# A change to a kernel

A Trainium2 kernel in Tile. Each change is traced through the code before it is run; then its result is given, and at the end why.

## The inputs

From the reference program:

~~~python
D_MODEL = 1024
BATCH = 1
SEQ = 512
DEPTH = 2
GRID_W = 64
CTX_LEN = 256
EPS = 1e-6
N_REC = (DEPTH + 1) // 2
N_ATT = DEPTH // 2
A_HEADS = 4
A_KEY = 128
A_VAL = D_MODEL // (2 * A_HEADS)
A_QK = A_HEADS * A_KEY
A_V = A_HEADS * A_VAL
B_HEADS = 4
B_VAL = D_MODEL // (2 * B_HEADS)
B_KEY = B_VAL // 2
B_QK = B_HEADS * B_KEY
B_V = B_HEADS * B_VAL
B_GATE_RANK = 16
GLA_GATE_NORM = 16.0
LA_CHUNK = 32
REC_WIDTHS = (A_QK, A_QK, A_QK, A_V, A_V, B_QK, B_QK, B_V, B_GATE_RANK, B_GATE_RANK, B_V)
REC_IN = sum(REC_WIDTHS)
REC_OUT = A_V + B_V
C_HEAD_DIM = 64
C_HEADS = D_MODEL // C_HEAD_DIM
C_KV_HEADS = 4
C_Q = C_HEADS * C_HEAD_DIM
C_KV = C_KV_HEADS * C_HEAD_DIM
WINDOW = 128
ATT_BLOCK = 128
ROPE_BASE = 10000.0
FFN_HIDDEN = -(-(8 * D_MODEL) // (3 * 256)) * 256
kernel_name = 'hybrid_hgrn2_gla_swa_dit_block'
_drawn_inputs = setup_inputs
def setup_inputs(seed: int = 0) -> dict:
    key = jax.random.key(seed)
    ks = jax.random.split(key, 19)
    def nrm(k, shape, fan_in, gain=1.0):
        return jax.random.normal(k, shape, jnp.float32) * (gain * fan_in ** -0.5)
    return {
        'x': jax.random.normal(ks[0], (BATCH, SEQ, D_MODEL), jnp.float32),
        'c': jax.random.normal(ks[1], (BATCH, D_MODEL), jnp.float32),
        'ctx': jax.random.normal(ks[2], (BATCH, CTX_LEN, D_MODEL), jnp.float32),
        'c_ctx': jax.random.normal(ks[3], (D_MODEL,), jnp.float32),
        'ada_w': nrm(ks[4], (DEPTH, D_MODEL, 6 * D_MODEL), D_MODEL, 0.5),
        'ada_b': 0.02 * jax.random.normal(ks[5], (DEPTH, 6 * D_MODEL), jnp.float32),
        'norm_g': 1.0 + 0.05 * jax.random.normal(ks[6], (DEPTH, 4, D_MODEL), jnp.float32),
        'rec_w_in': nrm(ks[7], (N_REC, D_MODEL, REC_IN), D_MODEL),
        'rec_w_out': nrm(ks[8], (N_REC, REC_OUT, D_MODEL), REC_OUT),
        'rec_lb_logits': 0.5 * jax.random.normal(ks[9], (N_REC + 1, 2, A_QK), jnp.float32),
        'rec_w_g2': nrm(ks[10], (N_REC, 2, B_GATE_RANK, B_QK), B_GATE_RANK),
        'rec_b_g2': 0.1 * jax.random.normal(ks[11], (N_REC, 2, B_QK), jnp.float32),
        'rec_gn_a': 1.0 + 0.05 * jax.random.normal(ks[12], (N_REC, A_VAL), jnp.float32),
        'rec_gn_b': 1.0 + 0.05 * jax.random.normal(ks[13], (N_REC, B_VAL), jnp.float32),
        'att_w_qkv': nrm(ks[14], (N_ATT, D_MODEL, C_Q + 2 * C_KV), D_MODEL),
        'att_w_o': nrm(ks[15], (N_ATT, C_Q, D_MODEL), C_Q),
        'att_sink': 0.5 * jax.random.normal(ks[16], (N_ATT, C_HEADS), jnp.float32),
        'ffn_w_in': nrm(ks[17], (DEPTH, D_MODEL, 2 * FFN_HIDDEN), D_MODEL),
        'ffn_w_out': nrm(ks[18], (DEPTH, FFN_HIDDEN, D_MODEL), FFN_HIDDEN),
    }
def setup_inputs(seed=0):
    import zlib
    import numpy as np
    out = dict(_drawn_inputs(seed))
    spreads = {}
    factors = {'rec_lb_logits': 6.447,
     'rec_b_g2': 5.602,
     'rec_gn_a': 5.418,
     'rec_gn_b': 5.057,
     'att_sink': 8.0}
    for name, (base, spread) in spreads.items():
        noise = np.random.default_rng([zlib.crc32(name.encode()), seed]).standard_normal(out[name].shape)
        drawn = base * np.exp(spread * noise) if base else spread * noise
        out[name] = __import__('jax').numpy.asarray(drawn.astype(out[name].dtype))
    for name, factor in factors.items():
        out[name] = (out[name] * factor).astype(out[name].dtype)
    return out
~~~

## The kernel

This version passes the check below. Parts that the changes do not touch are left out, as marked.

~~~python
from contextlib import ExitStack
import numpy as np
import concourse.bass as bass
import concourse.tile as tile
from concourse import mybir
from concourse._compat import with_exitstack
from concourse.tile_scheduler_rust import get_on_chip_tiles_read_by_instruction as tiles_read
from concourse.tile_scheduler_rust import get_on_chip_tiles_written_by_instruction as tiles_written
F32 = mybir.dt.float32
F32R = mybir.dt.float32r
U8 = mybir.dt.uint8
AF = mybir.ActivationFunctionType
# ... lines 13 to 15 left out
P = 128
KD = 8
NT_L, NT_C = 512, 256
CH = 64
HID = 22
# ... lines 21 to 37 left out
def block_kernel(ctx, tc, plan, xT, cT, vecs, w2, cst, atm, rope, ada, rec_a, rec_v, rec_g, rec_o, qk_w, v_w, wo_w, ff_in, ff_out, out):
    nc = tc.nc
    mm = nc.tensor.matmul
    base = ctx.enter_context(tc.tile_pool(name="base", bufs=1))
    wp = ctx.enter_context(tc.tile_pool(name="wp", bufs=1))
    up = ctx.enter_context(tc.tile_pool(name="up", bufs=1))
    state = {"pools": [], "n": 0}
    def uid(s):
        state["n"] += 1
        return f"{s}{state['n']}"
# ... lines 48 to 50 left out
    def ut(shape, dt=F32, name="u"):
        return slot(up, "u", shape, dt, name)
    hpool = {}
    def ht(shape, name):
        if hpool.get("n", 0) > 0:
            hpool["n"] -= 1
            return slot(hpool["p"], "h", shape, F32R, name)
        return ut(shape, F32R, name=name)
    NH2 = SLOTS["h"]
    HS = (slice(0, 256), slice(256, 512))
    SPL = 6
    DV, DY = True, False
    WB = 3
    WS = 2
# ... lines 65 to 81 left out
    SL, SC = Stream("l", NT_L), Stream("c", NT_C)
# ... lines 83 to 91 left out
    cfg = {"hi": "p", "lo": "d", "n": 0, "pri": 0, "evp": 150, "ll": False}
    def wload(src, n):
        with ExitStack() as es:
            if cfg["pri"]:
                es.enter_context(tc.high_priority(offset=cfg["pri"]))
            raw = wp.tile([P, 1024], F32, name=uid("raw"), tag="raw", bufs=WB + 1)
            nc.sync.dma_start(out=raw[:, :n], in_=src)
            hi = wp.tile([P, 1024], F32R, name=uid("whi"), tag="whi", bufs=WB)
            lo = wp.tile([P, 1024], F32R, name=uid("wlo"), tag="wlo", bufs=WB)
            q = cfg["n"]
            cfg["n"] += 1
            if cfg["hi"][q % len(cfg["hi"])] == "p":
                nc.gpsimd.tensor_scalar(hi[:, :n], raw[:, :n], 1.0, 0.0, ALU.mult, ALU.add)
            else:
                nc.scalar.copy(hi[:, :n], raw[:, :n])
            (nc.gpsimd if cfg["lo"][q % len(cfg["lo"])] == "p" else nc.vector).tensor_sub(
                lo[:, :n], raw[:, :n], hi[:, :n].bitcast(F32))
        return hi, lo
    def whold(src, n=1024):
        out_ = []
        with ExitStack() as es:
            if cfg["pri"]:
                es.enter_context(tc.high_priority(offset=cfg["pri"]))
            raw = wp.tile([P, 1024], F32, name=uid("raw"), tag="raw", bufs=WB + 1)
            nc.sync.dma_start(out=raw[:, :n], in_=src)
            for i in range(0, n, 512):
                w = min(512, n - i)
                c = slice(i, i + w)
                hi, lo = ht([P, 512], "kwh")[:, :w], ht([P, 512], "kwl")[:, :w]
# ... lines 121 to 126 left out
                (nc.gpsimd if cfg["lo"][q % len(cfg["lo"])] == "p" else nc.vector).tensor_sub(lo, raw[:, c], hi.bitcast(F32))
                out_.append((hi, lo))
        return out_
    def wparts(src, n, key, hold):
        if hold is None:
            return [wload(src, n) + (n // 128,)]
        if key not in hold:
            hold[key] = [(hi, lo, min(4, (n - 512 * i) // 128)) for i, (hi, lo) in enumerate(whold(src, n))]
        return hold[key]
    def gemm_a(ps, wparts, ahi, alo, st, sl=slice(None)):
        acc3(ps, wparts, [(ch(ahi, st, k)[:, sl], ch(alo, st, k)[:, sl]) for k in range(sum(w[2] for w in wparts))])
    def acc3(ps_, wparts, act):
        ws = [(hi[:, j * 128 : (j + 1) * 128], lo[:, j * 128 : (j + 1) * 128]) for hi, lo, nk in wparts for j in range(nk)]
        q = []
        for (wh, wl), (ah, al) in zip(ws, act):
            q += [(wh, ah), (wl, ah)] if cfg["ll"] else [(wh, ah), (wh, al), (wl, ah)]
        if cfg["ll"]:
            q += [(wh, al) for (wh, _), (_, al) in zip(ws, act)]
        for i, (a, b) in enumerate(q):
            mm(ps_, a, b, start=(i == 0), stop=(i == len(q) - 1))
    def gemm_b(ps, whalves, ahi, alo, st, tt):
        t = slice(tt * 128, (tt + 1) * 128)
        kp = KD // len(whalves)
        for k in range(KD):
            hi, lo = whalves[k // kp]
# ... lines 152 to 159 left out
    def ps(tag, shape=(P, 512)):
        c = PC[tag]
        if c in SLOTS:
            return slot(pmm, c, list(shape), F32, "ps_" + tag)
        return pmm.tile(list(shape), F32, name=uid("ps_" + tag), tag=tag, bufs=PB[tag])
# ... lines 165 to 174 left out
    def psg():
        t = rr["tags"][rr["i"] % len(rr["tags"])]
        rr["i"] += 1
        return ps(t)
# ... lines 179 to 183 left out
    def ada_gen(l, parts, dst, hfs=(0, 1)):
# ... lines 185 to 192 left out
        for i, (part, hf) in enumerate(prods):
            for q in range(4):
                for j in range(2):
                    raw = arx[0]()
# ... lines 197 to 209 left out
        for i, (part, hf) in enumerate(prods):
# ... lines 211 to 218 left out
        for hf in [slice(4 * h, 4 * h + 4) for h in hfs]:
# ... lines 220 to 225 left out
    class Acc:
        def __init__(self, st, dve=False):
# ... lines 228 to 233 left out
        def add(self, src, sl, sv=None, own=False):
# ... lines 235 to 257 left out
    def rstd_bc(acc, sl):
        st = acc.st
        n = (sl.stop - sl.start) // P
        with ExitStack() as es:
            if 0:
                es.enter_context(tc.high_priority(offset=0))
            pst = ps("tr")
            for i in range(n):
                t0 = sl.start + i * 128
                src = [t[:, r, t0 : t0 + 128] for t, s_ in zip(acc.t, acc.seen) for r in range(st.r) if (t0, r) in s_]
                src += [t[:, r, t0 - a.start : t0 - a.start + 128] for t, a in acc.extra if a.start <= t0 < a.stop
                        for r in range(t.shape[1])]
                for q, v in enumerate(src):
                    mm(pst[:, i : i + 1], v, ones, start=(q == 0), stop=(q == len(src) - 1))
            sd = sm(4, "sd")
            nc.scalar.activation(sd[:, :n], pst[:, :n], AF.Sqrt, bias=epsc, scale=1.0 / 1024.0)
            rs = sm(4, "rs")
            nc.vector.reciprocal(rs[:, :n], sd[:, :n])
            bc = ps("tr")
            for i in range(n):
                mm(bc[:, i * 128 : (i + 1) * 128], rs[:, i : i + 1].to_broadcast([P, P]), ident, start=True, stop=True)
        return bc[:, : n * P].unsqueeze(1).to_broadcast([P, st.r, n * P])
# ... lines 280 to 282 left out
    def full(st):
        return slice(0, st.nt)
    def sumsq(tiles, st):
        a = Acc(st)
        for t in tiles:
            a.add(t, full(st))
        return a
    def norm_mod(tiles, acc, G, sh, j, u, sl, st=None):
        if acc is not None:
            st = acc.st
            bc = rstd_bc(acc, sl)
            yield
        late = []
        key = uid("nm") if 1 else None
        def low(i, t):
            if acc is None and 0:
                follow(key, nc.vector.tensor_sub(u[1][i][:, :, sl], t, u[0][i][:, :, sl].bitcast(F32)))
                return
            for r in range(st.r):
                k = i * st.r + r
                follow(key, nc.vector.scalar_tensor_tensor(u[1][i][:, r, sl], t[:, r, :], sh[:, j, k : k + 1],
                                                           u[0][i][:, r, sl].bitcast(F32), ALU.add, ALU.subtract))
        for i in range(st.ntile):
            t = ut([P, st.r, st.nt], name="nt")[:, :, sl] if acc is not None else tiles[i][:, :, sl]
            for r in range(st.r):
                k = i * st.r + r
                g_ = G[:, j, k : k + 1]
                if acc is not None:
                    follow(key, nc.vector.scalar_tensor_tensor(t[:, r, :], tiles[i][:, r, sl], g_, bc[:, r, :],
                                                               ALU.mult, ALU.mult))
                elif 0:
                    nc.scalar.activation(t[:, r, :], t[:, r, :], AF.Identity, bias=sh[:, j, k : k + 1], scale=g_)
                    continue
                else:
                    follow(key, nc.vector.tensor_scalar(t[:, r, :], t[:, r, :], g_, None, ALU.mult))
                nc.scalar.activation(u[0][i][:, r, sl], t[:, r, :], AF.Identity, bias=sh[:, j, k : k + 1])
            if acc is None and 0:
                nc.scalar.copy(u[0][i][:, :, sl], t)
            late.append((i, t))
            if len(late) > 1:
                low(*late.pop(0))
            yield
        for v_ in late:
            low(*v_)
        yield
    def residual(tiles, ys, yacc, gg, j, xacc, sl, pat=""):
        st = yacc.st
        bc = rstd_bc(yacc, sl)
        key = uid("res") if 1 else None
        yield
        for i in range(st.ntile):
            y = ys[i][:, :, sl]
            p_ = pat and pat[i] == "p"
            if p_:
                for r in range(st.r):
                    k = i * st.r + r
                    follow(key, nc.vector.scalar_tensor_tensor(y[:, r, :], y[:, r, :], gg[:, j, k : k + 1], bc[:, r, :],
                                                               ALU.mult, ALU.mult))
                follow(key, nc.gpsimd.tensor_add(tiles[i][:, :, sl], tiles[i][:, :, sl], y))
            else:
                follow(key, nc.vector.tensor_mul(y, y, bc))
            for r in range(0 if p_ else st.r):
                k = i * st.r + r
                follow(key, nc.vector.scalar_tensor_tensor(tiles[i][:, r, sl], y[:, r, :], gg[:, j, k : k + 1],
                                                    tiles[i][:, r, sl], ALU.mult, ALU.add))
            if xacc is not None:
                xacc.add(tiles[i][:, :, sl], sl, None, i >= st.ntile - 0)
            yield
    def new_u(st, alloc=None):
        return tuple([(alloc or ut)([P, st.r, st.nt], F32R, name="u" + n_) for _ in range(st.ntile)] for n_ in "hl")
    def evac_y(st, m, p_, ys, yacc, sl):
        with tc.high_priority(offset=cfg["evp"]):
            nc.scalar.copy(ch(ys, st, m)[:, sl], p_)
            yacc.add(p_, sl, m % st.r, m >= KD - 0)
    def new_ys(st, name="y"):
        return [ut([P, st.r, st.nt], name=name) for _ in range(st.ntile)]
    def proj_out(st, src, nparts, a, ys, yacc, ms, sl):
        n = sl.stop - sl.start
        for m in ms:
            parts = []
            for q in range(nparts):
                s_, w = src(m, q)
                hi, lo = wload(s_, w)
                parts.append((hi, lo, w // 128))
            p_ = psg()[:, :n]
            gemm_a(p_, parts, a[0], a[1], st, sl)
            evac_y(st, m, p_, ys, yacc, sl)
# ... lines 370 to 383 stand in the diff
            s = ut([P, st.nt], name="fs")[:, :n]
            with tc.high_priority(offset=cfg["evp"]):
                nc.scalar.activation(s, pg[0], AF.Silu)
                nc.vector.tensor_mul(s, s, pg[1])
# ... lines 388 to 536 stand in the diff
        for m in ms:
            parts = []
            for a in range(0, nk, 8):
                b = min(nk, a + 8)
                parts += wparts(ff_out[l, m, :, (k0 + a) * 128 : (k0 + b) * 128], (b - a) * 128, (m, a),
                                hold if m in keep else None)
            p_ = psg()[:, :n]
            gemm_a(p_, parts, h[0], h[1], SL, sl)
            y = ys[m][:, 0, sl]
            with tc.high_priority(offset=150):
                if first:
                    nc.scalar.copy(y, p_)
                else:
                    nc.vector.tensor_add(y, y, p_)
                if last:
                    yacc.add(y, sl, 0, m >= KD - 0)
            yield
    def ffn_src(l):
        def src(m, q):
            a, b = (0, 1024, 2048, 2816)[q : q + 2]
            return ff_out[l, m, :, a:b], b - a
        return src
    def ffn_out(st, l, h, ys, yacc, ms, sl):
        return proj_out(st, ffn_src(l), 3, h, ys, yacc, ms, sl)
# ... lines 561 to 567 stand in the diff
                pass
    def seq(*gens):
        for g in gens:
            yield from g
    def call(f):
        f()
        yield
    def merge(main, side, ratio):
        acc = 0.0
        for _ in main:
            acc += ratio
            while acc >= 1.0:
                acc -= 1.0
                next(side, None)
            yield
        yield from side
    lbm, lb, oml = (base.tile([P, 8], F32, name=n) for n in ("lbm", "lb", "oml"))
    e0, e1 = base.tile([P, 8], F32, name="lbe0"), base.tile([P, 8], F32, name="lbe1")
    nc.vector.tensor_max(lbm, vec("lb0"), vec("lb1"))
    nc.vector.tensor_sub(e0, vec("lb0"), lbm)
    nc.vector.tensor_sub(e1, vec("lb1"), lbm)
    nc.scalar.activation(e0, e0, AF.Exp)
    nc.scalar.activation(e1, e1, AF.Exp)
    nc.vector.tensor_add(e1, e0, e1)
    nc.vector.reciprocal(e1, e1)
    nc.vector.tensor_mul(lb, e0, e1)
    nc.vector.tensor_scalar(oml, lb, -1.0, 1.0, ALU.mult, ALU.add)
    V0 = ExitStack()
    gp = V0.enter_context(tc.tile_pool(name="gp", bufs=1))
    nx = [NX]
    def xt(shape, dt, name):
        if nx[0] > 0:
            nx[0] -= 1
            return gp.tile(shape, dt, name=uid(name), tag="ux", bufs=NX)
        return ut(shape, dt, name=name)
    FC, FL = full(SC), full(SL)
    ada0 = {}
    G1 = None
    uc = new_u(SC)
    if 0:
        arx[0] = lambda: gp.tile([P, 512], F32, name=uid("ar"), tag="ux", bufs=NX)
    ul = new_u(SL, xt)
    xl0, xl0n = [], []
    def pre_lat():
        xl0.extend(load_x(SL, xT))
        a_ = sumsq(xl0, SL)
        yield
        if 1:
            bc = rstd_bc(a_, FL)
            for i in range(SL.ntile):
                t = ut([P, 1, 512], name="nt")
                nc.vector.tensor_mul(t, xl0[i], bc)
                xl0n.append(t)
                yield
        else:
            xl0n.append(a_)
    XE = 0
    adat[0] = "mm"
# ... lines 626 to 629 left out
    bc0 = rstd_bc(xca, FC)
# ... lines 631 to 635 left out
    if 1:
        drain(ada_gen(0, (1, 0), ada0, (0,)))
        G1 = scale_vec(ada0[1], ng(0, 0), True, None, (0,))
        if XE == 1:
            drain(pre_lat())
        adat[0] = "mm"
        drain(ada_gen(0, (1, 0), ada0, (1,)))
        scale_vec(ada0[1], ng(0, 0), True, G1, (1,))
    else:
        if XE == 1:
            drain(pre_lat())
        drain(ada_gen(0, (1, 0), ada0))
        G1 = scale_vec(ada0[1], ng(0, 0), True)
# ... lines 649 to 655 left out
    drain(norm_mod(xcn, None, G1, ada0[0], 1, uc, FC, st=SC))
# ... lines 657 to 672 left out
    H = (slice(0, 64), slice(64, 128))
# ... lines 674 to 677 left out
    def proj_one(st, idx, u):
        hi, lo = wload(rec_a[idx], 1024)
        p_ = psg()[:, : st.nt]
# ... lines 681 to 700 left out
        for st in (SC, SL):
# ... lines 702 to 741 left out
        for hf in range(2):
# ... lines 743 to 753 left out
        p_ = proj_one(st, 16, u)
        with tc.high_priority(offset=cfg["evp"]):
# ... lines 756 to 828 left out
    def kv_of(kT, v, c):
        kv = ps("kv")
        lo = 64 * (c % 2)
# ... lines 832 to 845 left out
        return gp.tile([P, 4, CH], F32, name=uid("T"), tag="T", bufs=6)
# ... lines 847 to 857 left out
        nc.scalar.activation(ss, ss, AF.Sqrt, bias=epsc, scale=1.0 / 128.0)
# ... lines 859 to 861 left out
    def gla_a(st):
# ... lines 863 to 867 left out
        T = [None] * npair
        ob = [None] * npair
        ss = base.tile([P, npair, 4], F32, name=uid("oss"), tag=f"oss{st.name}", bufs=2)
        for d in (1, 0):
# ... lines 872 to 905 left out
            R = carry.get(("A", d), (None,))[0]
            for tt in range(npair) if d == 0 else range(npair - 1, -1, -1):
# ... lines 908 to 916 left out
                for s in (0, 1) if d == 0 else (1, 0):
# ... lines 918 to 921 left out
                    if not (is_l and c == (n - 1 if d == 0 else 0)):
                        kv3 = kv_of(kT, f.vA, c)
                        R = ut([P, 4, 128], name="R")
# ... lines 925 to 964 left out
    def gla_b_feat(st):
# ... lines 966 to 1005 left out
        f0, f1 = H
# ... lines 1007 to 1018 left out
    def gla_b(st):
# ... lines 1020 to 1023 left out
        f0, f1 = H
# ... lines 1025 to 1048 left out
        for tt in range(npair):
            T = [new_t(), new_t()]
# ... lines 1051 to 1053 left out
            for c in (2 * tt, 2 * tt + 1):
# ... lines 1055 to 1058 left out
                else:
                    s_ = ut([P, 4, 128], name="SBf")
# ... lines 1061 to 1085 left out
    def gate_y(st, g, y):
# ... lines 1087 to 1093 left out
        for tt in range(st.ntok):
# ... lines 1095 to 1100 left out
            for h in range(4):
                hs, ts_ = slice(h * 128, (h + 1) * 128), slice(tt * 128, (tt + 1) * 128)
                yh, yl = ch(y[0], st, g * 4 + h)[:, ts_], ch(y[1], st, g * 4 + h)[:, ts_]
                nc.scalar.copy(yh, tr[:, hs])
                nc.vector.tensor_sub(yl, tr[:, hs], yh.bitcast(F32))
            yield
    def rec_out(st, y, ys, yacc):
        gn = vec("gn")
        for m in range(KD):
            raw = wp.tile([P, 1024], F32, name=uid("raw"), tag="raw", bufs=WB + 1)
            nc.sync.dma_start(out=raw, in_=rec_o[m])
            hi = wp.tile([P, 1024], F32R, name=uid("whi"), tag="whi", bufs=WB)
            lo = wp.tile([P, 1024], F32R, name=uid("wlo"), tag="wlo", bufs=WB)
            for g in range(2):
                s = slice(g * 512, (g + 1) * 512)
                nc.scalar.mul(hi[:, s], raw[:, s], gn[:, g : g + 1])
                nc.vector.scalar_tensor_tensor(lo[:, s], raw[:, s], gn[:, g : g + 1], hi[:, s].bitcast(F32),
                                               ALU.mult, ALU.subtract)
            p_ = psg()[:, : st.nt]
            gemm_a(p_, [(hi, lo, KD)], y[0], y[1], st)
# ... lines 1121 to 1123 left out
    rr["tags"] = ["mm", "mm", "kv", "kv", "kv"]
    def setpri(v):
        cfg["pri"] = v
# ... lines 1127 to 1130 left out
    def late(f):
        yield from f()
    cfg["pri"] = 0
    SH = 0
    zside = iter(())
    if SH:
# ... lines 1137 to 1139 left out
        drain(seq(ga, rec_v_group(SC, 0, uc)))
    else:
        rest = iter(())
        ga = rec_group_a(SC, uc)
        for i in range(6):
            cfg["pri"] = 0 if i < 4 else 0
            next(ga)
        cfg["pri"] = 200
        drain(merge(seq(ga, rec_v_group(SC, 0, uc)), norm_lat0(), 0.7))
    rr["tags"] = ["mm"]
    engines("rb")
    rr["tags"] = ['mm']
    drain(merge(seq(rest, rec_group_b(SC, uc), rec_v_group(SC, 1, uc), rec_group_g(SC, uc)), seq(gla_a(SC), gla_b_feat(SC)), 2.8))
    engines("la")
    adat[0] = 'kv'
    rr["tags"] = ['mm', 'mm', 'kv']
    ycs, yoc, yac = new_u(SC), new_ys(SC), Acc(SC)
    drain(merge(merge(seq(rec_v_group(SL, 0, ul)) if SH else seq(rec_group_a(SL, ul), rec_v_group(SL, 0, ul)), ada_gen(0, (2, 4, 3, 5), ada0), 1.8),
                seq(gla_b(SC), gate_y(SC, 0, ycs), gate_y(SC, 1, ycs), rec_out(SC, ycs, yoc, yac)), 2.0))
    gg1 = scale_vec(ada0[2], ng(0, 1), False)
    G2 = scale_vec(ada0[4], ng(0, 2), True)
    gg2 = scale_vec(ada0[5], ng(0, 3), False)
    uc2 = new_u(SC)
    def ctx_mid():
        nonlocal xc
        xc = load_x(SC, cT)
        xa = Acc(SC, DV)
        yield from residual(xc, yoc, yac, gg1, 1, xa, FC, {'ln1': 'pppppppp', 'lw1': 'dpdpdpdp', 'lw0': 'pdddpddd', 'la0': 'dpdpdpdd', 'la1': 'dpdpdpdd', 'ln0': 'dddpdddp', 'cm': 'pdddpddd', 'lm': 'dddpdddp'}.get("cm", ""))
        yield from norm_mod(xc, xa, G2, ada0[3], 1, uc2, FC)
    ada1 = {}
    side = {"a": lambda: seq(gla_a(SL), gla_b_feat(SL), ctx_mid()),
            "b": lambda: seq(gla_a(SL), ctx_mid(), gla_b_feat(SL)),
            "c": lambda: seq(merge(gla_a(SL), ctx_mid(), 0.3), gla_b_feat(SL)),
            "d": lambda: seq(ctx_mid(), gla_a(SL), gla_b_feat(SL))}["c"]()
    engines("lb")
    rr["tags"] = ['mm']
    main_ = seq(rec_group_b(SL, ul), rec_v_group(SL, 1, ul), rec_group_g(SL, ul))
    if 0 == 0:
        drain(merge(main_, side, 3.6))
    else:
        drain(merge(merge(main_, side, 3.6), ada_gen(1, (0, 1, 2, 3, 4, 5)[:0], ada1), 1.5))
    yls, yol, yal = new_u(SL), new_ys(SL), Acc(SL)
    hc = new_h(SC)
    engines("ci")
    rr["tags"] = ["mm", "mm", "kv"]
    drain(merge(ffn_in(SC, 0, uc2, hc, range(HID), FC), seq(gla_b(SL), gate_y(SL, 0, yls), gate_y(SL, 1, yls)), 0.8))
    engines("ro")
    drain(rec_out(SL, yls, yol, yal))
    V0.close()
# ... lines 1189 to 1203 stand in the diff
    xca = Acc(SC, DV)
    adat[0] = "o"
    GA = 13
    hl0 = new_h(SL, GA)
    side = seq(residual(xc, yc2, ya2, gg2, 1, xca, FC, {'ln1': 'pppppppp', 'lw1': 'dpdpdpdp', 'lw0': 'pdddpddd', 'la0': 'dpdpdpdd', 'la1': 'dpdpdpdd', 'ln0': 'dddpdddp', 'cm': 'pdddpddd', 'lm': 'dddpdddp'}.get("c2", "")), ada_gen(1, tuple([0, 1, 2, 3, 4]), ada1))
# ... lines 1209 to 1218 stand in the diff
    drain(merge(lat_ffn0(), side, 0.7))
    G1 = scale_vec(ada1[1], ng(1, 0), True)
    uc3 = new_u(SC)
    hold_o = {}
    po = lambda ms, sl: out_part(0, hl0, GA, HID - GA, yl2, yla2, ms, sl, False, True, hold_o, [5, 6])
    engines("lo")
    drain(merge(po(range(SPL), FL), norm_mod(xc, xca, G1, ada1[0], 1, uc3, FC), 1.0))
    KVW = {}
    def kv_weights():
        for idx in (8, 9):
            KVW[idx] = whold(qk_w[idx])
            yield
        KVW["v"] = []
        for q in range(2):
            KVW["v"] += whold(v_w[q])
            yield
    engines("kw")
    hpool["n"] = NH2
    kp = 2
    if kp == 0:
        drain(kv_weights(), po(range(SPL, KD), HS[0]))
    elif kp == 1:
        drain(po(range(SPL, KD), HS[0]), kv_weights())
    elif kp == 2:
        drain(merge(po(range(SPL, KD), HS[0]), kv_weights(), 1.5))
    engines("lo2")
    xla = Acc(SL, DV)
    u3 = new_u(SL)
    def lat_next(h):
        yield from residual(xl, yl2, yla2, gg2, 0, xla, HS[h], {'ln1': 'pppppppp', 'lw1': 'dpdpdpdp', 'lw0': 'pdddpddd', 'la0': 'dpdpdpdd', 'la1': 'dpdpdpdd', 'ln0': 'dddpdddp', 'cm': 'pdddpddd', 'lm': 'dddpdddp'}.get("ln%d" % h, ""))
        yield from norm_mod(xl, xla, G1, ada1[0], 0, u3, HS[h])
    if "kv" == "po0":
        drain(ada_gen(1, tuple([]), ada1))
    drain(merge(po(range(SPL, KD), HS[1]), lat_next(0), 6.0))
    if "kv" == "po":
        drain(ada_gen(1, tuple([]), ada1))
# ... lines 1255 to 1262 left out
    def kcols(t, kv, c0, n):
        if c0 < 256:
            return (KCH, KCL)[t][kv // 2][:, kv % 2, c0 : c0 + n]
        return (KLH, KLL)[t][kv][:, c0 - 256 : c0 - 256 + n]
    swap = [i ^ 1 for i in range(32)]
    def k_stack(src, m, c0, n):
        for h in range(2):
            kv = 2 * m + h
            a = src[64 * h : 64 * h + 64, :n]
            own, oth = slice(64 * h, 64 * h + 64), slice(64 - 64 * h, 128 - 64 * h)
            kh, kl = kcols(0, kv, c0, n), kcols(1, kv, c0, n)
            nc.scalar.copy(kh[own], a)
            nc.scalar.copy(kh[oth], a)
# ... lines 1276 to 1286 left out
    def qk_proj(idx, u, st, sl):
        w = [(hi, lo, 4) for hi, lo in KVW[idx]] if idx in KVW else [wload(qk_w[idx], 1024) + (KD,)]
        p_ = psg()[:, : sl.stop - sl.start]
        gemm_a(p_, w, u[0], u[1], st, sl)
        return p_
    def v_proj(st, u, tts, t0):
        for tt in tts:
            p_ = psg()[:, :256]
            gemm_b(p_, KVW["v"], u[0], u[1], st, tt)
            nc.scalar.copy(VT[t0 + tt], p_)
            yield
    def kv_ctx():
        for m in range(2):
            p_ = qk_proj(8 + m, uc3, SC, FC)
            kc = ut([P, 256], name="kc")
            nc.scalar.copy(kc, p_)
            k_stack(kc, m, 0, 256)
            yield
        yield from v_proj(SC, uc3, range(2), 0)
    def kv_lat(h):
        for m in range(2):
            y = roped(qk_proj(8 + m, u3, SL, HS[h]), HS[h])
# ... lines 1309 to 1324 left out
    drain(merge(seq(kv_ctx(), kv_lat(0)) if 1 else seq(kv_lat(0), kv_ctx()), lat_next(1), 2.5))
    adat[0] = "o"
    if "kv" == "kv":
        drain(ada_gen(1, tuple([]), ada1))
# ... lines 1329 to 1336 left out
    def att(b, kv):
# ... lines 1338 to 1350 left out
        nk = 128 * len(ktiles)
        mx = [sm(4, "mx") for _ in banks]
        Ps = []
        for g in range(4):
            q = QS[kv * 4 + g][:, b * 128 : (b + 1) * 128]
            pt_ = ap_.tile([P, 640], F32, name=uid("P"), tag="P", bufs=NP)
            p0 = 0
            for bi, bk in enumerate(banks):
                sc = ps("kv")
                o0 = 0
                for c0, w in bk:
                    mm(sc[:, o0 : o0 + w], q, kcols(0, kv, c0, w), start=True, stop=False)
                    mm(sc[:, o0 : o0 + w], q, kcols(1, kv, c0, w), start=False, stop=True)
                    o0 += w
                nc.vector.tensor_tensor_reduce(pt_[:, p0 : p0 + o0], sc[:, :o0], am[bi], 1.0, -3.0e38,
                                               ALU.add, ALU.max, mx[bi][:, g : g + 1])
                p0 += o0
            Ps.append(pt_)
            yield
        sk = vec("sink", kv * 4, kv * 4 + 4)
# ... lines 1371 to 1375 left out
        nc.vector.tensor_scalar(nm, mx, -1.0, None, ALU.mult)
        for g in range(4):
            nc.scalar.activation(Ps[g][:, :nk], Ps[g][:, :nk], AF.Exp, bias=nm[:, g : g + 1],
# ... lines 1379 to 1384 left out
        for g in range(4):
            e_ = "pppp"[g]
            if e_ == "a":
                nc.scalar.mul(Ps[g][:, :nk], Ps[g][:, :nk], rd[:, g : g + 1])
            else:
                (nc.gpsimd if e_ == "p" else nc.vector).tensor_scalar(Ps[g][:, :nk], Ps[g][:, :nk], rd[:, g : g + 1], 0.0, ALU.mult, ALU.add)
        yield "a"
        o = ps("o")
        for j, kt in enumerate(ktiles):
            tr = ps("tr")
# ... lines 1395 to 1399 left out
            else:
                nc.scalar.copy(t_, tr)
            for i in range(2):
                mm(o[64 * i : 64 * i + 64, :256], VT[kt][:, kv * 64 : kv * 64 + 64], t_[:, 256 * i : 256 * i + 256],
                   start=(j == 0), stop=(j == len(ktiles) - 1))
            yield
        cs = slice((b % 2) * 128, (b % 2) * 128 + 128)
        o3 = o[:, :256].rearrange("p (g t) -> p g t", g=2)
        oh = OT[b // 2][0][kv][:, :, cs]
        nc.scalar.copy(oh, o3)
        nc.vector.tensor_sub(OT[b // 2][1][kv][:, :, cs], o3, oh.bitcast(F32))
        yield
    def piped(units, depth):
        live = []
        for u_ in units:
            g_ = att(*u_)
            for t in g_:
                yield
                if t == "a":
                    break
            live.append(g_)
            if len(live) > depth:
                yield from live.pop(0)
        yield from seq(*live)
    AD = 0
    rr["tags"] = ["mm"]
    if "kv" == "q":
        drain(ada_gen(1, tuple([]), ada1))
    engines("at")
    drain(merge(piped([(b, kv) for kv in (0, 1) for b in (0, 1)], AD), q_lat(range(4, 8)), 0.09))
    drain(piped([(b, kv) for kv in (2, 3) for b in (0, 1)], AD))
    yw, ywa, xla1 = new_ys(SL), Acc(SL, DY), Acc(SL, DV)
    hold_w = {}
    def wo(h):
        for m in range(KD):
            p_ = psg()[:, :256]
# ... lines 1436 to 1448 stand in the diff
    engines("wo")
    drain(merge(wo(1), lat_next2(0), 2.5))
    adat[0] = 'o'
    drain(ada_gen(1, tuple([5]), ada1))
    gg2b = scale_vec(ada1[5], ng(1, 3), False)
    P1.close()
    rr["tags"] = ["mm", "mm", "kv", "kv", "kv"]
    H3 = ctx.enter_context(tc.tile_pool(name="h2b", bufs=1))
    hpool["p"], hpool["n"] = H3, NH2
    GB = 13
    hl1 = new_h(SL, GB)
# ... lines 1460 to 1472 stand in the diff
    pf = lambda ms, sl: out_part(1, hl2, GB, HID - GB, yf, yfa, ms, sl, False, True, hold_p, [])
    engines("fo")
    SPT = 5
    drain(pf(range(SPT), FL), pf(range(SPT, KD), HS[0]))
    def last(h):
        for i, _ in enumerate(residual(xl, yf, yfa, gg2b, 0, None, HS[h], {'ln1': 'pppppppp', 'lw1': 'dpdpdpdp', 'lw0': 'pdddpddd', 'la0': 'dpdpdpdd', 'la1': 'dpdpdpdd', 'ln0': 'dddpdddp', 'cm': 'pdddpddd', 'lm': 'dddpdddp'}.get("la%d" % h, ""))):
            if i > 0:
                nc.sync.dma_start(out=out[:, i - 1, HS[h]], in_=xl[i - 1][:, 0, HS[h]])
            yield
    drain(merge(pf(range(SPT, KD), HS[1]), last(0), 3.0))
    drain(last(1))
_OUT_SHAPE = (P, KD, NT_L)
def _layout(inp):
    f = lambda n: np.ascontiguousarray(np.asarray(inp[n], dtype=np.float32))
    cols = lambda v: v.reshape(-1, P).T
    A = {}
    A["xT"] = f("x")[0].T.reshape(KD, P, NT_L).transpose(1, 0, 2)
    A["cT"] = f("ctx")[0].T.reshape(KD, P, NT_C).transpose(1, 0, 2)
    v = np.zeros((P, VEC_W), np.float32)
    def put(n, a):
        v[:, VEC[n][0] : VEC[n][1]] = a
    put("c", np.stack([cols(f("c")[0]), cols(f("c_ctx"))], axis=2).reshape(P, 16))
    put("adab", np.concatenate([cols(f("ada_b")[l]) for l in range(2)], axis=1))
    put("ng", cols(f("norm_g").reshape(-1)))
    lbl = f("rec_lb_logits")
    put("lb0", cols(lbl[0].reshape(-1)))
    put("lb1", cols(lbl[1].reshape(-1)))
    bg = f("rec_b_g2")[0].reshape(2, 4, 64)
    put("bg2", bg.transpose(0, 2, 1).reshape(P, 4))
    put("gn", np.stack([f("rec_gn_a")[0], f("rec_gn_b")[0]], axis=1))
    put("sink", np.broadcast_to(f("att_sink")[0][None, :], (P, 16)))
    A["vecs"] = v
    w2 = np.zeros((32, 4, 2, 64), np.float32)
    g2 = f("rec_w_g2")[0].reshape(2, 16, 4, 64)
    w2[0:16, :, 0] = g2[0]
# ... lines 1508 to 1519 left out
    L = np.where(kj >= qi, 0.0, -1e30)
    R = np.where(kj <= qi, 0.0, -1e30)
    z = np.zeros((P, P))
    A["atm"] = np.concatenate([z, z, L, z, R, z, z, z, R], axis=1).astype(np.float32)
    t = np.arange(NT_L)
    half = 32
    inv = (10000.0 ** (-np.arange(0, half, 2, dtype=np.float32) / half)).astype(np.float32)
    ang = np.concatenate([(t // 64)[:, None].astype(np.float32) * inv, (t % 64)[:, None].astype(np.float32) * inv], axis=-1)
    cs, sn = np.cos(ang).T, np.sin(ang).T
# ... lines 1529 to 1542 left out
    half_k = lambda s: np.stack([np.stack([kxm(w[q * 512 : (q + 1) * 512, s + hf * 256 : s + hf * 256 + 256])
                                           for q in range(2)]) for hf in range(2)])
# ... lines 1545 to 1551 left out
    wo = f("att_w_o")[0].reshape(4, 2, 2, 64, 1024).transpose(0, 2, 1, 3, 4).reshape(1024, 1024)
    A["wo_w"] = mt(wo)
    fi = f("ffn_w_in")
    A["ff_in"] = np.stack([np.stack([mt(fi[l][:, :2816]), mt(fi[l][:, 2816:])], axis=1) for l in range(2)])
# ... lines 1556 to 1558 left out
_INS = ["xT", "cT", "vecs", "w2", "cst", "atm", "rope", "ada", "rec_a", "rec_v", "rec_g", "rec_o", "qk_w", "v_w",
        "wo_w", "ff_in", "ff_out"]
# ... lines 1561 to 1569 left out
        for i, (name, tiles) in enumerate(uses):
# ... lines 1571 to 1598 left out
def kernel(**inputs):
# ... lines 1600 to 1603 left out
    def program(plan, trace_only=False):
        nc = _bacc.Bacc("TRN2", target_bir_lowering=False, num_devices=1)
        args = [nc.dram_tensor(f"in_{n}_dram", arr[n].shape, mybir.dt.from_np(arr[n].dtype), kind="ExternalInput").ap()
                for n in _INS]
        args.append(nc.dram_tensor("out_0_dram", _OUT_SHAPE, F32, kind="ExternalOutput").ap())
# ... lines 1609 to 1635 left out
~~~

## The check

Each version is built for the chip and then run in the instruction-level simulator with its race detector on. The run must end, and the outputs must be finite and agree with the reference within bounds. A version can fail by a data race, a semaphore race, a deadlock, NaN or inf, wrong values, a read of memory that it has not written, or a refusal by the build. The simulator fills memory that was never written with NaN and refuses most reads of bytes that still belong to an earlier tile. Tile gives a tile its slot at its first write; tiles of one tag take their slots in the order in which the code first writes them, while other ready work may be reordered; a deadlock over slots is found when the kernel is built.

## Change 1, to the kernel above

~~~diff
--- before.py
+++ after.py
@@ -370,14 +370,14 @@
             yield
     def new_h(st, n=HID):
         return tuple([ht([P, st.r, st.nt], name="h" + n_) for _ in range(n // st.r)] for n_ in "hl")
-    def ffn_in(st, l, u, h, ms, sl, m0=0):
+    def ffn_in(st, l, u, h, ms, sl, m0=0, hold=None, keep=()):
         n = sl.stop - sl.start
         for m in ms:
             pg = []
             for q in range(2):
-                hi, lo = wload(ff_in[l, m, q], 1024)
+                w = wparts(ff_in[l, m, q], 1024, (m, q), hold if (m, q) in keep else None)
                 p_ = psg()[:, :n]
-                gemm_a(p_, [(hi, lo, KD)], u[0], u[1], st, sl)
+                gemm_a(p_, w, u[0], u[1], st, sl)
                 pg.append(p_)
                 if q == 0:
                     yield
@@ -388,149 +388,6 @@
             hh = ch(h[0], st, m - m0)[:, sl]
             nc.scalar.copy(hh, s)
             nc.vector.tensor_sub(ch(h[1], st, m - m0)[:, sl], s, hh.bitcast(F32))
-            yield
-    SCH = (("s2", "11", 0, 0), ("s5", "22", 0, 1), ("A22", "c", 1, 0), ("A11", "b", 1, 1), ("s1", "a", 3, 0), ("s7", "e", 2, 0),
-           ("s6", "d", 2, 1))
-    def split(src, w):
-        hi = wp.tile([P, 1024], F32R, name=uid("whi"), tag="whi", bufs=WB)
-        lo = wp.tile([P, 1024], F32R, name=uid("wlo"), tag="wlo", bufs=WB)
-        if 'a' == "a":
-            nc.scalar.copy(hi[:, :w], src)
-        else:
-            nc.gpsimd.tensor_scalar(hi[:, :w], src, 1.0, 0.0, ALU.mult, ALU.add)
-        nc.vector.tensor_sub(lo[:, :w], src, hi[:, :w].bitcast(F32))
-        return hi, lo
-    def str_weights(src1, src2, w):
-        with tc.high_priority(offset=200):
-            raw = []
-            for s_ in (src1, src2):
-                r = wp.tile([P, 1024], F32, name=uid("raw"), tag="raw", bufs=WB + 1)
-                nc.sync.dma_start(out=r[:, : 2 * w], in_=s_)
-                raw.append(r)
-            g, u_ = raw
-            L, R, B = slice(0, w), slice(w, 2 * w), slice(0, 2 * w)
-            ws = hpool["p"].tile([P, 1024], F32, name=uid("ws"), tag="ws", bufs=WS)
-            e = {"p": nc.gpsimd, "d": nc.vector}
-            en = [e[c] for c in "pppdp"]
-            en[0].tensor_sub(ws[:, R], u_[:, L], g[:, L])
-            en[1].tensor_add(u_[:, L], u_[:, L], u_[:, R])
-            en[2].tensor_add(ws[:, L], g[:, L], g[:, R])
-            W = {}
-            def put(hl, *names):
-                for i, n_ in enumerate(names):
-                    W[n_] = tuple(t[:, i * w : (i + 1) * w] for t in hl)
-            put(split(u_[:, B], 2 * w), "s2", "A22")
-            put(split(ws[:, B], 2 * w), "s5", "s6")
-            en[3].tensor_sub(g[:, R], g[:, R], u_[:, R])
-            put(split(g[:, B], 2 * w), "A11", "s7")
-            en[4].tensor_add(g[:, L], g[:, L], u_[:, R])
-            put(split(g[:, L], w), "s1")
-        return W
-    def str_unit(W, B, nk):
-        T = [None] * 4
-        o = ut([P, 2, 256], name="so")
-        x = ut([P, 2, 256], name="sx")
-        y = ut([P, 2, 256], name="sy")
-        for w, b, t, c in SCH:
-            if T[t] is None:
-                T[t] = ps("mm" if t == 3 else "kv").rearrange("p (c n) -> p c n", c=2)
-            acc3(T[t][:, c, :], [W[w] + (nk,)], B[b])
-            yield
-            with tc.high_priority(offset=cfg["evp"]):
-                if w == "s5":
-                    nc.scalar.copy(y, T[0])
-                elif w == "A11":
-                    nc.vector.tensor_add(o, T[1], y)
-                    for i in range(2):
-                        nc.vector.tensor_sub(x[:, i, :], T[1][:, i, :], y[:, 1 - i, :])
-                elif w == "s1":
-                    m1 = ut([P, 256], name="m1")
-                    nc.scalar.copy(m1, T[3][:, 0, :])
-                elif w == "s6":
-                    nc.vector.tensor_add(y, T[2], m1.unsqueeze(1).to_broadcast([P, 2, 256]))
-        (nc.gpsimd if "p" == "p" else nc.vector).tensor_add(y, y, x)
-        return o, y
-    def ffn_in_s(l, U, h, ms, m0=0):
-        for m in ms:
-            W = str_weights(ff_in[l, m, 0], ff_in[l, m, 1], 512)
-            o, y = yield from str_unit(W, U, 4)
-            nc.scalar.activation(o[:, 1, :], o[:, 1, :], AF.Silu)
-            nc.scalar.activation(y[:, 0, :], y[:, 0, :], AF.Silu)
-            f = ut([P, 2, 256], name="fs")
-            for i in range(2):
-                (nc.gpsimd if "pp"[i] == "p" else nc.vector).tensor_mul(f[:, i, :], y[:, i, :], o[:, i, :])
-            hh = h[0][m - m0]
-            f = f.rearrange("p c n -> p (c n)").unsqueeze(1)
-            nc.scalar.copy(hh, f)
-            nc.vector.tensor_sub(h[1][m - m0], f, hh.bitcast(F32))
-            yield
-    def str_operand(tiles, xacc, G, sh, j, U, conv):
-        F = [[None] * 4, [None] * 4]
-        def hl(c, i, src):
-            hi, lo = (ht([P, 2, 256], name="U" + n_) for n_ in "hl")
-            nc.scalar.copy(hi, src)
-            nc.vector.tensor_sub(lo, src, hi.bitcast(F32))
-            for r in range(2):
-                U[c][2 * i + r] = (hi[:, r, :], lo[:, r, :])
-        def comb(c, i, a, b, sub, eng):
-            t = ut([P, 2, 256], name="Us")
-            (eng.tensor_sub if sub else eng.tensor_add)(t, a, b)
-            hl(c, i, t)
-        def half(hf):
-            sl = HS[hf]
-            bc = rstd_bc(xacc, sl)
-            yield
-            for i in (0, 2, 1, 3):
-                t = F[hf][i] = ut([P, 2, 256], name="F")
-                for r in range(2):
-                    k = 2 * i + r
-                    nc.vector.scalar_tensor_tensor(t[:, r, :], tiles[k][:, 0, sl], G[:, j, k : k + 1], bc[:, 0, :],
-                                                   ALU.mult, ALU.mult)
-                    ts_ = 'a'
-                    if ts_ == "a":
-                        nc.scalar.activation(t[:, r, :], t[:, r, :], AF.Identity, bias=sh[:, j, k : k + 1])
-                    else:
-                        nc.vector.tensor_scalar(t[:, r, :], t[:, r, :], sh[:, j, k : k + 1], None, ALU.add)
-                c = f"{i // 2 + 1}{hf + 1}"
-                if c in ("11", "22") or conv:
-                    hl(c, i % 2, t)
-                yield
-                if hf == 0 and i > 1:
-                    comb("c", i - 2, F[0][i], F[0][i - 2], True, nc.gpsimd)
-                    yield
-            if hf == 0:
-                return
-            cn = 'pddp'
-            e = {"p": nc.gpsimd, "d": nc.vector}
-            for i in range(2):
-                (b11, b21), (b12, b22) = ((F[h_][i], F[h_][i + 2]) for h_ in range(2))
-                for q, (c, x, y, sub) in enumerate((("b", b12, b22, True), ("a", b11, b22, False), ("e", b21, b22, False),
-                                                    ("d", b11, b12, False))):
-                    comb(c, i, x, y, sub, e[cn[q]])
-                    yield
-        return half
-    def new_U():
-        return {c: [None] * 4 for c in ("11", "12", "21", "22", "a", "b", "c", "d", "e")}
-    def conv_u(U, hf):
-        return [U[f"1{hf + 1}"][k] for k in range(4)] + [U[f"2{hf + 1}"][k] for k in range(4)]
-    def gemm_c(ps_, parts, uc_):
-        acc3(ps_, parts, uc_)
-    def ffn_in_c(l, U, h, ms, hf, hold, keep):
-        sl = HS[hf]
-        for m in ms:
-            pg = []
-            for q in range(2):
-                p_ = psg()[:, :256]
-                gemm_c(p_, wparts(ff_in[l, m, q], 1024, (m, q), hold if (m, q) in keep else None), conv_u(U, hf))
-                pg.append(p_)
-                yield
-            s_ = ut([P, 256], name="fs")
-            with tc.high_priority(offset=cfg["evp"]):
-                nc.scalar.activation(s_, pg[0], AF.Silu)
-                nc.vector.tensor_mul(s_, s_, pg[1])
-            hh = h[0][m][:, 0, sl]
-            nc.scalar.copy(hh, s_)
-            nc.vector.tensor_sub(h[1][m][:, 0, sl], s_, hh.bitcast(F32))
             yield
     def out_part(l, h, k0, nk, ys, yacc, ms, sl, first, last, hold=None, keep=()):
         n = sl.stop - sl.start
@@ -561,7 +418,7 @@
     def engines(ph):
         cfg["pri"] = {}.get(ph, 200)
         cfg["ll"] = ph in []
-        cfg["hi"], cfg["lo"] = {'co': ['a', 'ddp'], 'rb': ['p', 'ddp'], 'ci': ['a', 'd'], 'kv': ['a', 'ddp'], 'wo': ['pa', 'd'], 'l0': ['pa', 'd'], 'lo2': ['p', 'dp'], 'kw': ['a', 'd']}.get(ph, ("p", "d"))
+        cfg["hi"], cfg["lo"] = {'co': ['a', 'ddp'], 'rb': ['p', 'ddp'], 'ci': ['a', 'd'], 'kv': ['a', 'ddp'], 'wo': ['pa', 'd'], 'l0': ['a', 'd'], 'f1': ['a', 'd'], 'lo2': ['p', 'dp'], 'kw': ['a', 'd']}.get(ph, ("p", "d"))
     def drain(*gens):
         for g in gens:
             for _ in g:
@@ -1189,15 +1046,15 @@
     H2 = ExitStack()
     hpool["p"], hpool["n"] = H2.enter_context(tc.tile_pool(name="h2", bufs=1)), NH2
     yc2, ya2 = new_ys(SC), Acc(SC)
-    U2 = new_U()
+    u2 = []
     xl = None
     xla = Acc(SL, DV)
     def lat_mid():
         nonlocal xl
         xl = load_x(SL, xT)
         yield from residual(xl, yol, yal, gg1, 0, xla, FL, {'ln1': 'pppppppp', 'lw1': 'dpdpdpdp', 'lw0': 'pdddpddd', 'la0': 'dpdpdpdd', 'la1': 'dpdpdpdd', 'ln0': 'dddpdddp', 'cm': 'pdddpddd', 'lm': 'dddpdddp'}.get("lm", ""))
-        half = str_operand(xl, xla, G2, ada0[3], 0, U2, False)
-        yield from seq(half(0), half(1))
+        u2.extend(new_u(SL))
+        yield from norm_mod(xl, xla, G2, ada0[3], 0, u2, FL)
     engines("co")
     drain(merge(ffn_out(SC, 0, hc, yc2, ya2, range(KD), FC), lat_mid(), 3.8))
     rr["tags"] = ["mm", "mm", "kv", "kv", "kv"]
@@ -1209,10 +1066,10 @@
     yl2, yla2 = new_ys(SL), Acc(SL, DY)
     def lat_ffn0():
         nonlocal hl0
-        yield from ffn_in_s(0, U2, hl0, range(GA))
+        yield from ffn_in(SL, 0, u2, hl0, range(GA), FL)
         yield from out_part(0, hl0, 0, GA, yl2, yla2, range(KD), FL, True, False)
         hl0 = new_h(SL, HID - GA)
-        yield from ffn_in_s(0, U2, hl0, range(GA, HID), GA)
+        yield from ffn_in(SL, 0, u2, hl0, range(GA, HID), FL, GA)
         if 7 & 1:
             preload_sqrt()
     engines("l0")
@@ -1436,13 +1293,14 @@
             gemm_a(p_, wparts(wo_w[m], 1024, m, hold_w if m in [0, 1] else None), OT[h][0], OT[h][1], SC)
             evac_y(SL, m, p_, yw, ywa, HS[h])
             yield
-    U4 = new_U()
+    u4 = []
     gg1 = scale_vec(ada1[2], ng(1, 1), False)
     G2 = scale_vec(ada1[4], ng(1, 2), True)
-    half4 = str_operand(xl, xla1, G2, ada1[3], 0, U4, True)
     def lat_next2(h):
         yield from residual(xl, yw, ywa, gg1, 0, xla1, HS[h], {'ln1': 'pppppppp', 'lw1': 'dpdpdpdp', 'lw0': 'pdddpddd', 'la0': 'dpdpdpdd', 'la1': 'dpdpdpdd', 'ln0': 'dddpdddp', 'cm': 'pdddpddd', 'lm': 'dddpdddp'}.get("lw%d" % h, ""))
-        yield from half4(h)
+        if not u4:
+            u4.extend(new_u(SL))
+        yield from norm_mod(xl, xla1, G2, ada1[3], 0, u4, HS[h])
     drain(merge(piped([(b, kv) for kv in range(4) for b in (2, 3)], AD), wo(0), 0.09))
     if 7 & 4:
         preload_sqrt()
@@ -1460,13 +1318,13 @@
     N0 = 5
     engines("f1")
     hold_f = {}
-    kf = [tuple(v) for v in [[0, 0], [0, 1]]]
-    drain(merge(seq(ffn_in_c(1, U4, hl1, range(N0), 0, hold_f, kf), ffn_in_c(1, U4, hl1, range(N0), 1, hold_f, kf)),
-                lat_next2(1), 1.1))
+    kf = [(m, q) for m in range(2) for q in range(2)]
+    drain(merge(seq(ffn_in(SL, 1, u4, hl1, range(N0), HS[0], 0, hold_f, kf),
+                    ffn_in(SL, 1, u4, hl1, range(N0), HS[1], 0, hold_f, kf)), lat_next2(1), 1.1))
     yf, yfa = new_ys(SL), Acc(SL, DY)
-    drain(ffn_in_s(1, U4, hl1, range(N0, GB)), out_part(1, hl1, 0, GB, yf, yfa, range(KD), FL, True, False))
+    drain(ffn_in(SL, 1, u4, hl1, range(N0, GB), FL), out_part(1, hl1, 0, GB, yf, yfa, range(KD), FL, True, False))
     hl2 = new_h(SL, HID - GB)
-    drain(ffn_in_s(1, U4, hl2, range(GB, HID), GB))
+    drain(ffn_in(SL, 1, u4, hl2, range(GB, HID), FL, GB))
     if 7 & 2:
         preload_sqrt()
     hold_p = {}
~~~

### Trace

1. Hunks in order.
 - `ffn_in` gains `hold` and `keep`. Its weights come from `wparts`: tags `raw`/`whi`/`wlo`, or held `ht` tiles.
 - The whole Strassen family is removed (`SCH`, `split`, `str_weights`, `str_unit`, `ffn_in_s`, `str_operand`, `new_U`, `conv_u`, `gemm_c`, `ffn_in_c`), and tag `ws` goes with it.
 - `engines`: `l0` becomes `['a','d']`, and a new `f1` entry is added.
 - `lat_mid`: `U2` becomes `u2`, filled by `new_u(SL)` and `norm_mod` over FL.
 - `lat_ffn0`: `ffn_in_s` becomes `ffn_in` over FL.
 - `lat_next2`: `half4` becomes `new_u` once, then `norm_mod` over `HS[h]`.
 - `f1`: two half-width `ffn_in` passes inside `merge(..., lat_next2(1), 1.1)`, `kf` grown to four keys, and the later `ffn_in_s` calls replaced.

2. Weights in `ffn_in`. With `hold` None, `wparts` returns `[wload(src, 1024) + (8,)]`, that is (hi, lo, 8). With a kept key, `whold` returns two pairs of 512 columns, and `min(4, (1024 - 512*i)//128)` gives 4 and 4. In both cases `acc3` forms eight weight blocks, and `gemm_a` supplies k = 0..7 through `sum(w[2])`. The removed `ffn_in_c` used the same source `ff_in[l, m, q]` with its eight k-blocks in the same order, so the layout agrees. Kept keys are (0,0), (0,1), (1,0), (1,1), and the keys given to `wparts` are the same `(m, q)` tuples. Nothing is wrong in the weights.

3. Shape and PSUM. For FL, n = 512, so one product fills 512 fp32 = 2 KiB, exactly a bank; the Trainium skill (PSUM) limits one matmul output to one bank. The accumulation is one group per `psg()` tile, from `start` at i = 0 to `stop` at the last. The evacuation `activation(s, pg[0], AF.Silu)` followed by `tensor_mul(s, s, pg[1])` takes only one PSUM tensor input on VectorE. That is legal.

4. Engines `l0` and `f1`: `hi` goes through `nc.scalar.copy` and `lo` through `nc.vector.tensor_sub`, both on SBUF with F32R output bitcast to F32 for the subtraction. These are operands that `wload` already supports.

5. Names. `u2 = []` is extended by the two lists of `new_u`, so `u2[0]` is the hi list and `u2[1]` the lo list. `lat_ffn0` touches `u2` only after `drain(merge(ffn_out(...), lat_mid(), 3.8))`. `merge` ends with `yield from side`, so all eight hi and eight lo tiles over columns 0..511 are written before layer 0 reads them. Layer 0 closes.

6. Space. `u2` and `u4` take 16 tiles each from `ut`, and the Strassen operands no longer take `h` tiles. `kf` now holds 4 × 4 = 16 tiles of 512 columns, against 8. `SLOTS`, `slot` and the plan are left out, so the totals cannot be formed and no finding rests on them.

7. `u4`, first half. `drain(merge(wo(1), lat_next2(0), 2.5))` runs `lat_next2(0)` to its end, so `u4` exists with columns 0..255 of all 16 tiles written. Columns 256..511 are written only by `lat_next2(1)`, which is the side of the `f1` merge. Question: are they written, in code order, before the second `ffn_in` pass reads them?

8. Yields of the main generator. In `ffn_in` each m yields once at `if q == 0: yield` and once at the end; the evacuation lines printed in between contain no yield. Over `range(N0)` with `N0 = 5`, the `HS[0]` pass gives 5 × 2 = 10 yields. The removed `ffn_in_c` yielded after each q and at the end, 3 × 5 = 15.

9. Yields of the side. The latent stream has one row per tile and eight tiles: `tiles[k][:, 0, sl]` with k up to 7 in the removed code, and `xl[i - 1][:, 0, ...]` in `last`.
 - `residual`: one yield after `rstd_bc`, then eight, so steps 1..9.
 - `norm_mod` with `acc` set: step 10 is `rstd_bc` and a yield; steps 11..18 are i = 0..7; step 19 is the last `low`.
 - At step 11 only hi of tile 0 is written. `low` is delayed by one (`if len(late) > 1`), so lo of tile 0 comes at step 12 and lo of tile 7 at step 19.

10. The merge by hand, ratio 1.1. After main yield 1, acc = 1.1 and one side step has run. After yield 5, 5.5 in all, five steps. After yield 10, 11.0 in all, so ten or eleven side steps depending on float rounding. `for _ in main` then resumes main for its eleventh piece: `ffn_in(..., HS[1], ...)`, m = 0, q = 0. Its key (0,0) is already in `hold_f`, so no load happens, and `gemm_a` emits 24 matmuls at once. The order is (wh, ah), (wh, al), (wl, ah) for each k.

11. What those matmuls read: `ch(u4[0], SL, k)[:, 256:512]` and the lo counterpart for k = 0..7. At that point at most hi of tile 0 is written in columns 256..511. The second matmul already reads lo of tile 0 there, which first gets a write at side step 12; tiles 1..7 have neither. The two writers of `u4` are `norm_mod` for `HS[0]`, which touches columns 0..255 only, and this later call. No other line writes those columns under that name.

12. Can Tile save the order? Dependencies follow the order of the code: the read comes first, so the later `scalar.activation` into those columns is made to wait for the matmul (a write after a read). Nothing places the write before the read. The slots were taken at the first write in `lat_next2(0)`, so the read is of an allocated tile whose second half is either NaN fill or an earlier `u` tile's bytes.

13. Did the old schedule have the same hole? Its first pass gave 15 yields, 16.5 in all, thus 16 side steps. `half(1)` needed 9 for `residual`, 1 for `rstd_bc` and 4 for its tiles, with `conv` writing hi and lo at once, so everything was ready at step 14. The old ratio sufficed; with 10 yields and a side of 19 steps it does not.

14. Weighing. The weight split, PSUM shapes, engine choice and layer 0 order close. Slot space for `u` and `h` rests on lines left out. The `f1` read of `u4` columns 256..511 follows from counted yields, independent of how ready work is reordered. The simulator should refuse that read before any resulting NaN or wrong value reaches the output. The forecast is a read of unwritten or stale bytes.

Verdict before the run: it reads memory that it has not written, or goes out of bounds (chance of passing: 4 in 100).

### Result

The version read memory that it had not written, or went out of bounds.

~~~text
RuntimeError: Attempt to read data for sbuf tensor ul2613_13788 (id: 2047) accessed memory that's potentially conflicting with
  - pT2540_13416 (line 50, id: 1995)
~~~

## Trying a fix

Steps 8 to 11 found it. `ul2613_13788` is likely the lo tile 0 of `u4` that step 11's second matmul reads, and `pT2540_13416` the slot's earlier tile. Ten main yields at 1.1 stop before side step 12; the ratio must cover all 19 steps.

~~~diff
--- before.py
+++ after.py
@@ -1321,5 +1321,5 @@
     kf = [(m, q) for m in range(2) for q in range(2)]
     drain(merge(seq(ffn_in(SL, 1, u4, hl1, range(N0), HS[0], 0, hold_f, kf),
-                    ffn_in(SL, 1, u4, hl1, range(N0), HS[1], 0, hold_f, kf)), lat_next2(1), 1.1))
+                    ffn_in(SL, 1, u4, hl1, range(N0), HS[1], 0, hold_f, kf)), lat_next2(1), 2.0))
     yf, yfa = new_ys(SL), Acc(SL, DY)
     drain(ffn_in(SL, 1, u4, hl1, range(N0, GB), FL), out_part(1, hl1, 0, GB, yf, yfa, range(KD), FL, True, False))
~~~

At ratio 2.0 the ten yields of the `HS[0]` pass run twenty side steps, and the accumulator is exact. All 19 are done, lo of tile 7 included, before the `HS[1]` pass emits its first matmul. The `nt` and `fs` tiles now take their slots in another order, so a slot deadlock or a read fault later in the run remains possible. The build already got through the weights held for four keys, which makes a pass likely. Chance of passing: 86 in 100.

The patched version passed the check.

The run confirms the cause: with all 19 steps ahead of the `HS[1]` pass, the refusal is gone, though the patched version was not run on a chip. The forecast's "twenty side steps" is loose arithmetic: the side has 19 yields, and the twentieth `next` finds it exhausted. This cures the fault by placing the writes before the reads in code order. It gives up the interleaving of the side with the `HS[1]` pass. Draining `lat_next2(1)` between the two passes would place the writes before the reads as well, though that was not run.

## Why change 1 failed

The deciding rule is that Tile takes dependencies in the order in which the code emits reads and writes, so a `merge` ratio that places a read before its write leaves it without a producer to wait for. Before the change, the extra yield per m of `ffn_in_c` together with a side whose operands were ready at step 14 kept that order; the old 16 side steps would not have covered the new side's 19. A chip would be harmed too: nothing makes the matmul wait for a write that comes later in the code, so it multiplies old bytes (not run).

The trace in hindsight. The forecast was right, by the real cause; steps 8 to 11 decided it. Recounted, the 10 main yields, 19 side steps, 24 matmuls, 16 held tiles, 15 old yields and 14 old side steps agree with the code.

Step 10 left ten or eleven side steps open; the refused tile's name fits eleven, since after ten the first bad operand would be a hi tile. Step 12 left open NaN fill or earlier bytes, and the message settles it as earlier bytes. Step 6 rested on left-out lines; the patched version, which passed with the same tiles, settles the space doubt.

To carry over. When a change alters how often a generator yields inside a ratio-driven `merge`, or at which step it writes, recount for each tile half that the side writes and the main generator of that `merge` reads: the main yields before its first read, times the ratio, must reach the side step that writes it.
